# A change to a kernel

A Trainium2 kernel in raw Bass. Each change is traced through the code before it is run; then its result is given, and at the end why.

## The inputs

From the reference program:

~~~python
D_MODEL = 1024
BATCH = 1
SEQ = 256
DEPTH = 2
D_MIX = D_MODEL
MLA_HEADS = 8
NOPE_DIM = 64
ROPE_DIM = 32
V_DIM = 64
QK_DIM = NOPE_DIM + ROPE_DIM
Q_RANK = 256
KV_RANK = 128
MLA_WIDTH = MLA_HEADS * V_DIM
LRU_WIDTH = D_MIX - MLA_WIDTH
LRU_BLOCKS = 8
LRU_BLOCK = LRU_WIDTH // LRU_BLOCKS
CONV_WIDTH = 4
LRU_C = 8.0
IN_SPLITS = (Q_RANK, Q_RANK + KV_RANK, Q_RANK + KV_RANK + ROPE_DIM,
             Q_RANK + KV_RANK + ROPE_DIM + LRU_WIDTH)
IN_COLS = Q_RANK + KV_RANK + ROPE_DIM + 2 * LRU_WIDTH
D_FF = 2816
N_EXPERTS = 8
TOP_K = 2
D_FF_EXPERT = 3584
N_DENSE = (DEPTH + 1) // 2
N_MOE = DEPTH // 2
ROPE_THETA = 10000.0
Q_BLOCK = 128
EPS = 1e-6
kernel_name = "hymba_mla_rglru_moe_adaln_trunk"
~~~

The reference program's inputs, by name, type and shape:

~~~text
x: float32 [1, 256, 1024]
c: float32 [1, 1024]
positions: int32 [1, 256]
w_ada: float32 [2, 2, 1024, 3072]
b_ada: float32 [2, 2, 3072]
norm_gain: float32 [2, 2, 1024]
w_in: float32 [2, 1024, 1440]
latent_gain: float32 [2, 384]
w_q_up: float32 [2, 256, 768]
w_kv_up: float32 [2, 128, 1024]
q_gain: float32 [2, 96]
k_gain: float32 [2, 96]
conv_w: float32 [2, 4, 512]
conv_b: float32 [2, 512]
w_a: float32 [2, 8, 64, 64]
b_a: float32 [2, 512]
w_x: float32 [2, 8, 64, 64]
b_x: float32 [2, 512]
lru_lambda: float32 [2, 512]
out_gain: float32 [2, 1024]
w_out: float32 [2, 1024, 1024]
ffn_w_gate: float32 [1, 1024, 2816]
ffn_w_up: float32 [1, 1024, 2816]
ffn_w_down: float32 [1, 2816, 1024]
router_w: float32 [1, 1024, 8]
moe_w_gate: float32 [1, 8, 1024, 3584]
moe_w_up: float32 [1, 8, 1024, 3584]
moe_w_down: float32 [1, 8, 3584, 1024]
~~~

## The kernel

This version passes the check below. Parts that the changes do not touch are left out, as marked.

~~~python
from contextlib import ExitStack
import numpy as np
import concourse.bass as bass
from concourse import mybir
from concourse.alu_op_type import AluOpType as ALU
F32 = mybir.dt.float32
F32R = mybir.dt.float32r
I32 = mybir.dt.int32
U32 = mybir.dt.uint32
ACT = mybir.ActivationFunctionType
AX = mybir.AxisListType.X
P = 128
# ... lines 13 to 19 left out
SPLITS = 3
# ... lines 21 to 25 left out
def trunk(nc, x_in, c_in, pos_in, w_ada, b_ada, norm_gain, w_in, latent_gain, w_q_up, w_kv_up, q_gain, k_gain,
          conv_w, conv_b, w_a, b_a, w_x, b_x, lru_lambda, out_gain, w_out, ffn_gate, ffn_up, ffn_down,
          router_w, moe_gate, moe_up, moe_down, out):
    _, SEQ, D = x_in.shape
# ... lines 30 to 42 left out
    D_FF = ffn_gate.shape[2]
# ... lines 44 to 46 left out
    NT = SEQ // P
    KD = D // P
    LT = LRU // P
    FW = FT * P
    CHUNKS = D_FF // FW
# ... lines 52 to 57 left out
    with ExitStack() as ctx:
# ... lines 59 to 65 left out
        def sem(name):
            if name not in sems:
                sems[name] = ctx.enter_context(nc.semaphore(name))
            return sems[name]
        ps = ctx.enter_context(nc.psum_tensor("ps", [P, 8, 512], F32))
        PIECE = KD * EW
        HALFP = PIECE // 2
        arena = sb("arena", SLOTS * PIECE)
        CELL = 3 * D
        CELLS = SLOTS * PIECE // CELL
# ... lines 76 to 78 left out
        hT, hTr = (v[:, :].rearrange("p (k n) -> p k n", k=KD) for v in two_views("hT", KD * SEQ))
# ... lines 80 to 88 left out
        colB = sb("colB", 96)
        adav = sb("adav", 4 * 24)[:, :].rearrange("p (a n) -> p a n", a=4)
        adaA = sb("adaA", 4 * KD)[:, :].rearrange("p (a n) -> p a n", a=4)
# ... lines 92 to 103 left out
        wh = splitr[:, 0:SPLITS * HALFP].rearrange("p (s n) -> p s n", s=SPLITS)
        wl = splitr[:, SPLITS * HALFP:].rearrange("p (s n) -> p s n", s=SPLITS)
# ... lines 106 to 114 left out
        xn = part(F, 0, NT, D)
# ... lines 116 to 147 left out
        mT = hT
        ygT = hT
# ... lines 150 to 154 left out
        hh = part(tokensr, 0, KD, SEQ)
        hl = hTr
# ... lines 157 to 161 left out
        hnat = part(F, 0, NT, D)
# ... lines 163 to 168 left out
        yh = part(tokensr, 2 * KD * P, D)
        yl = part(Fr, 2048, D)
        w_tok = rs[:, 32:34]
        w_slot = rs[:, 34:35]
        rowbuf = part(work, 12800, 512)
# ... lines 174 to 176 left out
        ynat = hT[:, 0:KD // 2, :].rearrange("p k n -> p (k n)")
        moe_gate_acc = part(tokens, 2 * D, D)
        moe_gate_bias = tokens[0:1, 0:D]
        gate_row = hT[:, KD // 2:KD, :].rearrange("p k n -> p (k n)")
# ... lines 181 to 186 left out
        SPLIT0, TOKENS = CELLS, CELLS + 2 * SPLITS * HALFP // CELL
        def place(cell, cols):
            if cell < CELLS:
                return arena[:, cell * CELL:cell * CELL + cols]
            if cell < TOKENS:
                return split[:, (cell - SPLIT0) * CELL:(cell - SPLIT0) * CELL + cols]
            return tokens[:, 0:cols]
        units = [("g", 0), ("u", 0)]
        for c in range(1, CHUNKS):
            units += [("g", c), ("u", c), ("d", c - 1)]
# ... lines 197 to 211 stand in the diff
        STEPS += [("gate", 1, k) for k in range(KD)] + [("ada", 2, k) for k in range(KD)]
        STEPS += [("ada", 3, k) for k in range(KD)]
        step = {name: n + 1 for n, name in enumerate(STEPS)}
        late = [("gate", 1, i, None, [("ada_step", step["ada", 1, KD - 1])] if i == 0 else [])
                for i in range(3)]
        late += [("bias", 1, 0, None, [("x_new", NT)])]
        late += [("ada", 2, k, (0, 1, 2, 1, 2, 1, 2, 1)[k],
                  [("ada_step", step["gate", 1, KD - 1] if k == 0 else step["gate", 1, 5] if k < 3 else
# ... lines 220 to 226 stand in the diff
            ("win", 1, 1, 7, [("f_lo", last_unit2)]),
            ("win", 1, 3, 8, []),
            ("win", 1, 2, 2, [("ada_step", step["ada", 2, 6])]),
            ("win", 1, 0, 1, [("ada_step", step["ada", 2, 7])]),
            ("ada", 3, 0, 3, [("f_lo", units.index(("d", 9)) + 1)]),
            ("ada", 3, 1, 4, []),
            ("bias", 2, 0, None, [("f_wused", 3 * CHUNKS)]),
            ("ada", 3, 2, 12, []),
            ("ada", 3, 3, 9, []),
            ("ada", 3, 4, 5, []),
            ("ada", 3, 5, 6, []),
            ("ada", 3, 6, 10, []),
            ("ada", 3, 7, 0, [("grow_ps", 3)]),
            ("small", 1, 0, None, [("wbd_zero", 2)]),
            ("wout", 1, 0, 9, [("ada_step", step["ada", 3, 3])]),
            ("wout", 1, 1, 10, [("ada_step", step["ada", 3, 6])]),
            ("wout", 1, 2, 12, []),
# ... lines 244 to 251 left out
        for i in range(SLOTS):
            fills.append(("moe", 0, i, None, {0: [("rec_ps", 4)], 2: [("rec", 2)], 3: [("rg_ps", 4)], 5: [("wout_done", 13)]}.get(i, [])))
        n_dma = {"ada": 1, "win": 1, "wout": 1, "small": 6}
        landed, total = {}, {}
        for kind, a, i, cell, _ in fills:
# ... lines 257 to 259 left out
        for kind, a, i, cell, _ in late:
            if kind == "ada":
                total["late", cell] = total.get(("late", cell), 0) + 16
                landed[kind, a, i] = (cell, total["late", cell])
        def fill_sem(cell):
            return sem("small_in" if cell is None else f"place{cell}_in")
        def late_sem(cell):
            return sem(f"late{cell}_in")
        def wait_fill(eng, kind, a, i):
            cell, value = landed[kind, a, i]
            eng.wait_ge(late_sem(cell) if (kind, a) == ("ada", 2) else fill_sem(cell), value)
            return cell
        def ada_cols(a):
            return 2 * D if a < 2 else 3 * D
        ffn_gate_bias = place(0, CELL)[0:1, 2 * D:]
        ffn_parts = part(hT.rearrange("p k n -> p (k n)"), 0, NT, 2, 512)
# ... lines 276 to 282 stand in the diff
            k0, n, cell, at = GATE[a][i]
            return (part(place(cell, CELL)[:, at:at + n * D], 0, n, D),
                    w_ada[0, a, k0 * P:(k0 + n) * P, 2 * D:].rearrange("(k p) n -> p k n", p=P))
        def unit(kind, c):
            at = (WORK0 + 2 * (c % 3)) * CELL + "gud".index(kind) * HALFP
            return arena[:, at:at + HALFP]
# ... lines 289 to 310 left out
        def _(sp):
            sp.dma_start(x[:, :, :], x_in[0].rearrange("(t p) d -> p t d", p=P)).then_inc(sem("x_in"), 16)
            def piece(i, e):
# ... lines 314 to 316 left out
                if kind == "d":
                    src = moe_down[0, es, c * EW:(c + 1) * EW, :].rearrange("e (f p) n -> p (e f) n", p=P)
                    dst = part(arena, at, EFT, D)
# ... lines 320 to 324 left out
            for n, (kind, a, i, cell, waits) in enumerate(fills):
# ... lines 326 to 332 left out
                if kind == "ffn":
                    f = slice(i * FW, (i + 1) * FW)
                    for u, src, dims in (("g", ffn_gate[0][:, f].rearrange("(k p) f -> p k f", p=P), (KD, FW)),
                                         ("u", ffn_up[0][:, f].rearrange("(k p) f -> p k f", p=P), (KD, FW)),
                                         ("d", ffn_down[0][f, :].rearrange("(f p) n -> p f n", p=P), (FT, D))):
                        sp.dma_start(part(unit(u, i), 0, *dims), src).then_inc(sem(f"ffn_{u}{i % 3}_in"), 16)
                    continue
                s = fill_sem(cell)
                if kind == "ada":
                    w = ada_cols(a)
                    sp.dma_start(place(cell, w), w_ada[a // 2, a % 2, i * P:(i + 1) * P, 0:w]).then_inc(s, 16)
# ... lines 344 to 358 left out
                else:
                    sp.dma_start(wq, w_q_up[a].rearrange("(k p) n -> p k n", p=P)).then_inc(s, 16)
                    sp.dma_start(wkv, w_kv_up[a]).then_inc(s, 16)
                    for g, w in enumerate((w_a, w_x)):
                        pair = w[a].rearrange("(i two) r c -> two r i c", two=2)
                        for two in range(2):
                            r = slice(64 * two, 64 * two + 64)
# ... lines 366 to 386 left out
        def _(pool):
# ... lines 388 to 395 left out
            for i, f in enumerate(inv_freq):
# ... lines 397 to 404 left out
            g.iota(iota[:, :], pattern=[[1, SEQ + 1]], base=0, channel_multiplier=0,
                   allow_small_or_imprecise_dtypes=True).then_inc(sem("consts"), 1)
# ... lines 407 to 413 stand in the diff
                    pool.wait_ge(sem("setup"), 2)
                g.memset(wbd[:, 0, :, :], 0.0).then_inc(sem("g2"), 1)
# ... lines 416 to 420 left out
                if l == 0:
                    for kind, a, k, cell, waits in late:
                        for name, value in waits:
                            pool.wait_ge(sem(name), value)
                        if kind == "gate":
# ... lines 426 to 428 left out
                        if kind == "bias":
                            g.dma_start(ffn_gate_bias, b_ada[0, 1, 2 * D:].unsqueeze(0))\
                                .then_inc(sem("late_bias_in"), 16)
                            continue
                        g.dma_start(place(cell, 3 * D), w_ada[a // 2, a % 2, k * P:(k + 1) * P, :])\
                            .then_inc(late_sem(cell), 16)
            pool.wait_ge(sem("ada_red"), 4)
            g.dma_start(moe_gate_bias, b_ada[1, 1, 2 * D:].unsqueeze(0)).then_inc(sem("late_bias_in"), 16)
# ... lines 437 to 442 left out
        def _(pe):
            mm = nc.tensor.matmul
            tr = nc.tensor.transpose
            def ada_rows(k):
                w = place(wait_fill(pe, "ada", 0, k), 2 * D)
# ... lines 448 to 450 left out
                last.then_inc(sem("ada_row"), 1)
# ... lines 452 to 455 left out
            def ada_columns(acc, js, bank, last_step):
                pe.wait_ge(sem("ada_step"), last_step)
                for j in js:
                    last = mm(ps[:, bank, j:j + 96], acc[:, j * P:(j + 1) * P], ones[:, 0:96],
                              start=True, stop=True)
# ... lines 461 to 483 stand in the diff
                    last = tr(ps[:, tile_bank(n, t) + j // 4, (j % 4) * P:(j % 4 + 1) * P], xn[:, t, j * P:(j + 1) * P],
                              ident[:, :])
                last.then_inc(sem("xT_ps"), 1)
            def tile_ready(n, t):
                pe.wait_ge(sem("hT_act"), tile_count(n, t))
                pe.wait_ge(sem("hT_dve"), tile_count(n, t))
            def mixer(l):
                if l == 0:
                    pe.wait_ge(sem("cpad"), 2)
# ... lines 493 to 504 stand in the diff
                    gate_row_sums(place(0, CELL)[:, 2 * D:], 6)
                    tile_transposes(2, 1)
# ... lines 507 to 509 left out
                def win(k, a, b):
                    return parts[k // 2][:, k % 2, a:b]
                def latents(t, k):
                    return mm(ps[:, 4 + t, 0:LAT], hT[:, k, t * P:(t + 1) * P], win(k, 0, LAT),
                              start=(k == 0), stop=(k == KD - 1), skip_group_check=True)
                def recurrent(which, k):
                    b0 = (6, 0)[which]
                    for i in range(LT):
                        c0 = LAT + which * LRU + i * P
                        last = mm(ps[:, b0 + i // 2, (i % 2) * SEQ:(i % 2 + 1) * SEQ], win(k, c0, c0 + P),
                                  hT[:, k, :], start=(k == 0 and i % 2 == 0), stop=(k == KD - 1),
                                  skip_group_check=True)
                    return last
                for i in range(4):
                    parts.append(part(place(wait_fill(pe, "win", l, i), 2 * IN_COLS), 0, 2, IN_COLS))
# ... lines 525 to 534 left out
                    if i == 3:
                        last.then_inc(sem("rec_ps"), 1)
# ... lines 537 to 539 left out
                        for c in range(3):
                            for t in range(NT):
                                last = tr(ps[:, 2 + c // 2, (c % 2) * SEQ + t * P:(c % 2) * SEQ + (t + 1) * P],
# ... lines 543 to 546 left out
                    if l == 0 and i == 2:
                        pe.wait_ge(sem("ada_step"), step["gate", 0, KD - 1])
                        gate_row_sums(gacc, 2)
                last.then_inc(sem("rec_ps"), 1)
                pe.wait_ge(sem("cT"), l + 1)
                wait_fill(pe, "small", l, 0)
                for t, (bq, bk) in enumerate(((4, 2), (6, 0))):
# ... lines 554 to 610 left out
                for h in range(H):
                    last = tr(ps[:, 4 + h // 4, (h % 4) * P:(h % 4 + 1) * P], s0[:, h, :], ident[:, :])
                last.then_inc(sem("pT_ps"), 1)
                for half, b0 in ((0, 6), (1, 0)):
                    pe.wait_ge(sem("p"), 3 * l + 2 + half)
                    for kt in range(NT):
                        for h in range(4 * half, 4 * half + 4):
                            last = tr(ps[:, b0 + kt, (h % 4) * P:(h % 4 + 1) * P], s1[:, h, kt * P:(kt + 1) * P],
# ... lines 619 to 624 left out
                last.then_inc(sem("o_ps"), 1)
# ... lines 626 to 630 left out
                        for kt in range(NT):
                            last = mm(ps[:, 7, h * V:(h + 1) * V], PT[:, 1 + kt, h, :], v_sb[:, kt, h * V:(h + 1) * V],
                                      start=(kt == 0), stop=(kt == NT - 1))
# ... lines 634 to 641 stand in the diff
                        last = tr(ps[:, i // 2, (i % 2) * SEQ + t * P:(i % 2) * SEQ + (t + 1) * P],
# ... lines 643 to 651 stand in the diff
                        last = mm(ps[:, bank, :], mT[:, k, t * P:(t + 1) * P],
                                  parts[k // 3][:, k % 3, half * 512:(half + 1) * 512], start=(k == k0),
                                  stop=(k == k0 + LT - 1))
                    last.then_inc(sem("wout_done"), 1)
                pe.wait_ge(sem("mT_a"), 2 * l + 1)
# ... lines 657 to 664 stand in the diff
                    for i in range(LT):
                        last = mm(ps[:, 3, t:t + 1], la[:, i, t * P:(t + 1) * P], ones[:, 0:1],
                                  start=(i == 0), stop=(i == LT - 1))
                last.then_inc(sem("rss_ps"), 1)
                pe.wait_ge(sem("mT_a"), 2 * l + 2)
                for t in range(NT):
                    for half in range(2):
                        if t == 1 and half == 1:
# ... lines 673 to 679 stand in the diff
                    mm(out_, h, xl, start=False, stop=False, skip_group_check=True)
                    return mm(out_, lo, xh, start=False, stop=last_, skip_group_check=True)
                def down_triple(out_, xh, xl, at, first, last_):
                    b, c0 = at
                    h, lo = wh[:, b, c0:c0 + 512], wl[:, b, c0:c0 + 512]
# ... lines 685 to 687 left out
                for n, (kind, c) in enumerate(units):
                    if n == len(units) - 1:
# ... lines 690 to 692 left out
                        ada_reduce(place(0, 3 * D), 2 * KD, 0, step["ada", 2, KD - 1])
                    pe.wait_ge(sem("f_lo"), n + 1)
                    if kind == "d":
                        pe.wait_ge(sem("fl"), c + 1)
                        for t in range(NT):
                            for half in range(2):
                                for f in range(FT):
                                    fs = slice(f * SEQ + t * P, f * SEQ + (t + 1) * P)
                                    last = down_triple(ps[:, 4 + 2 * t + half, :], fh[:, c % 2, fs], fl[:, c % 2, fs],
                                                       (n % SPLITS, f * D + half * 512), c == 0 and f == 0,
                                                       c == CHUNKS - 1 and f == FT - 1)
                                if c == CHUNKS - 1 and (t, half) != (NT - 1, 1):
# ... lines 705 to 707 left out
                    if kind == "g" and c >= 2:
                        pe.wait_ge(sem("f_hid"), c - 1)
# ... lines 710 to 716 stand in the diff
            def experts():
                def logits(t):
                    for k in range(KD):
                        last = mm(ps[:, 2 + t, 0:NE], hT[:, k, t * P:(t + 1) * P], rw[:, k, :],
                                  start=(k == 0), stop=(k == KD - 1))
                    last.then_inc(sem("lg_ps"), 1)
                tile_transposes(3, 0)
# ... lines 724 to 727 left out
                tile_transposes(3, 1)
# ... lines 729 to 733 left out
                for t in range(NT):
                    for j in range(KD):
                        last = tr(ps[:, 4 + 2 * t + j // 4, (j % 4) * P:(j % 4 + 1) * P], hT[:, j, t * P:(t + 1) * P],
# ... lines 737 to 838 left out
            tr(ps[:, 0, P:P + 96], rowsB[0:96, :], ident[0:96, 0:96]).then_inc(sem("cols_ps"), 1)
# ... lines 840 to 847 left out
        def _(act):
# ... lines 849 to 859 left out
            for i, v in enumerate((q_gain, k_gain)):
# ... lines 861 to 863 left out
            for l in range(DEPTH):
                for i, v in enumerate((q_gain, k_gain)):
# ... lines 866 to 869 left out
            A(cact[:, :], colA[:, C0:C0 + KD], ACT.Tanh, scale=0.5).then_inc(sem("a_set"), 1)
            A(m2ls[:, :], colA[:, LM:LM + 8], ACT.Abs).then_inc(sem("a_set"), 1)
            act.wait_ge(sem("a_set"), 2)
            A(m2ls[:, :], m2ls[:, :], ACT.Exp, scale=-1.0).then_inc(sem("a_set"), 1)
# ... lines 874 to 876 left out
            A(identr[:, :], ident[:, :], ACT.Copy).then_inc(sem("a_set"), 1)
            A(maskr, mask, ACT.Copy).then_inc(sem("a_set"), 1)
# ... lines 879 to 883 left out
            def evacuate_tile(n, t):
                act.wait_ge(sem("xT_ps"), tile_count(n, t))
                act.wait_ge(sem("mod"), n + 1)
                for j in range(KD // 2):
# ... lines 888 to 916 stand in the diff
                for t in range(NT):
                    act.wait_ge(sem("cn"), 2 * l + t + 1)
                    for i, (a, b) in enumerate(((0, Q_RANK), (Q_RANK, RAW), (RAW, LAT))):
                        last = A(sq[:, t, a:b], cn[:, t, a:b], ACT.Square, scale=float((b - a) ** -0.5),
# ... lines 921 to 924 left out
                act.wait_ge(sem("rec_ps"), 2 * l + 1)
                A(xp[:, :, TAPS - 1:], bank2(6).rearrange("p (i n) -> p i n", i=LT), ACT.Copy).then_inc(sem("xp"), 1)
                act.wait_ge(sem("xp"), l + 1)
                for i in range(LT):
                    last = A(lx[:, i, :], xp[:, i, 0:SEQ], ACT.Identity, bias=colA[:, CB + 4 * l + i:CB + 4 * l + i + 1],
                             scale=colA[:, CW + 16 * l + i:CW + 16 * l + i + 1])
                last.then_inc(sem("tap0"), 1)
                act.wait_ge(sem("rec_ps"), 2 * l + 2)
                A(gr, bank2(0).rearrange("p (i n) -> p i n", i=LT), ACT.Copy).then_inc(sem("rec_sb"), 1)
                act.wait_ge(sem("rec_sb"), l + 1)
                A(lq, gr, ACT.Square).then_inc(sem("g_sq"), 1)
                def squares(t):
# ... lines 937 to 946 left out
                    A(v_sb[:, t, :].rearrange("p (h n) -> p h n", h=H), kv[:, :, NOPE:NOPE + V], ACT.Copy,
                      scale=rs[:, 33 + 3 * t:34 + 3 * t]).then_inc(sem("v"), 1)
                def turned_q(t, bq):
                    act.wait_ge(sem("qkT_ps"), 4 * l + 2 * t + 1)
                    A(qT[0:QK, :, t * P:(t + 1) * P], ps[0:QK, bq:bq + 2, :].rearrange("p b (h n) -> p (b h) n", h=4),
                      ACT.Copy, scale=gainc[0:QK, 4 + l:5 + l]).then_inc(sem("qT"), 1)
# ... lines 953 to 957 left out
                A(kT[0:QK, :, 0:P], ps[0:QK, 2:4, :].rearrange("p b (h n) -> p (b h) n", h=4), ACT.Copy)\
# ... lines 959 to 961 left out
                def gate_tanh(g, dst):
                    act.wait_ge(sem("rg_ps"), 2 * l + g + 1)
                    for i in range(LT):
                        last = A(dst[:, i, :], ps[:, 2 + i // 2, (i % 2) * SEQ:(i % 2 + 1) * SEQ], ACT.Tanh,
                                 bias=hb[:, g * 8 + l * LT + i:g * 8 + l * LT + i + 1], scale=0.5)
                    last.then_inc(sem("rg"), 1)
                def exps(n, buf, b0, keys, at, heads):
                    act.wait_ge(sem("nmax"), 3 * l + n + 1)
                    per = 512 // keys
                    for h in heads:
                        src = ps[:, b0 + (h - heads[0]) // per, (h % per) * keys:(h % per + 1) * keys]
                        last = A(buf[:, h, :], src, ACT.Exp, bias=mx[:, at + h:at + h + 1], scale=SCALE,
# ... lines 974 to 980 left out
                A(PT[:, 1, 4:8, :].rearrange("p h n -> p (h n)"), ps[:, 0, :], ACT.Copy).then_inc(sem("pT_a"), 1)
                act.wait_ge(sem("rg"), 2 * l + 1)
                for i in range(LT):
                    m = slice(l * LT + i, l * LT + i + 1)
                    last = A(lr[:, i, :], la[:, i, :], ACT.Exp, bias=nm2[:, m], scale=nm2[:, m])
                last.then_inc(sem("lt"), 1)
                for i in range(LT):
                    m = slice(l * LT + i, l * LT + i + 1)
                    last = A(la[:, i, :], la[:, i, :], ACT.Tanh, bias=m2ls[:, m], scale=m2ls[:, m])
                last.then_inc(sem("lt"), 1)
                act.wait_ge(sem("g_arg"), l + 1)
                A(lq, lq, ACT.Tanh, scale=GELU_B).then_inc(sem("g_tanh"), 1)
                act.wait_ge(sem("onT_ps"), l + 1)
                for i in range(2):
                    last = A(mT[:, i, :], ps[:, 0, i * SEQ:(i + 1) * SEQ], ACT.Copy,
                             scale=colA[:, OG + 8 * l + i:OG + 8 * l + i + 1])
# ... lines 997 to 1001 left out
                for t in range(NT):
                    A(part(work, (11776, 12288)[t], H * V), osb[:, t, :, :].rearrange("p h n -> p (h n)"), ACT.Square,
                      accum_out=st[:, t:t + 1]).then_inc(sem("ss_o"), 1)
                root(NT)
                act.wait_ge(sem("rec"), l + 1)
                for i in range(LT):
                    last = A(mT[:, LT + i, :], lx[:, i, :], ACT.Copy,
                             scale=colA[:, OG + 8 * l + LT + i:OG + 8 * l + LT + i + 1])
# ... lines 1010 to 1016 stand in the diff
            def dense():
                def high(n):
                    kind, c = units[n]
                    act.wait_ge(sem(f"ffn_{kind}{c % 3}_in"), 16 * (c // 3 + 1))
# ... lines 1021 to 1031 stand in the diff
                    if kind == "u":
                        act.wait_ge(sem("f_wused"), n + 1)
                        A(f_tg, ps[:, 2 * (c % 2), :], ACT.Tanh, scale=0.5).then_inc(sem("f_tanh"), 1)
                        act.wait_ge(sem("f_hid"), c + 1)
                        A(fh[:, c % 2, :], f_hid, ACT.Copy).then_inc(sem("fh"), 1)
                    if n + SPLITS < len(units):
                        high(n + SPLITS)
                act.wait_ge(sem("grow_ps"), 2)
                A(gacc, bank2(2), ACT.Copy).then_inc(sem("ffn_gate"), 1)
            def experts():
                norm(3)
                high(0, 1)
                for t in range(NT):
                    act.wait_ge(sem("hnat_ps"), t + 1)
                    A(hnat[:, t, :], bank2(4 + 2 * t), ACT.Copy).then_inc(sem("hnat"), 1)
                act.wait_ge(sem("grow_ps"), 4)
                A(gate_row, bank2(0), ACT.Copy).then_inc(sem("gate_row"), 1)
                act.wait_ge(sem("w_dif"), 1)
                A(st[:, 8:10], st[:, 8:10], ACT.Tanh, scale=0.5).then_inc(sem("w_exp"), 1)
                high_h(0)
                high(0, 2)
# ... lines 1053 to 1056 left out
            def high(p, j):
                i = j // 2
                n = NP // SLOTS * p + i // SLOTS + 1
                act.wait_ge(sem(f"piece{piece_slot(i)}_in"), 16 * n)
                act.wait_ge(sem("w_used"), p * HP + j + 1)
                A(wh[:, j % SPLITS, :], piece_half(j), ACT.Copy).then_inc(sem("w_hi"), 1)
            def high_h(p):
                for half in range(2):
                    act.wait_ge(sem("gath_ps"), 2 * p + half + 1)
                    A(hTh[:, half * 4:half * 4 + 4, :].rearrange("p k n -> p (k n)"), ps[:, 2 + half, :], ACT.Copy)\
                        .then_inc(sem("hT_hi"), 1)
            def one_pass(p):
                for j in range(HP):
                    if j == 0:
                        act.wait_ge(sem("y_sb"), p + 1)
                        A(yh, ynat, ACT.Copy).then_inc(sem("yh"), 1)
                    if j == 3:
                        act.wait_ge(sem("spread_ps"), 2 * p + 2)
                        act.wait_ge(sem("swT_ps"), p + 1)
                        A(swTr, ps[:, 7, 0:NT * P], ACT.Copy)
                        A(w_slot, ps[:, 7, NT * P:NT * P + 1], ACT.Copy).then_inc(sem("swT"), 1)
                    if j in silu_after:
                        c = silu_after[j]
                        act.wait_ge(sem("w_used"), p * HP + j + 1 + SPLITS)
                        A(e_tg, ps[:, 2 * (c % 2), :], ACT.Tanh, scale=0.5).then_inc(sem("e_tanh"), 1)
# ... lines 1082 to 1095 left out
        def _(dve):
            v = nc.vector
            chain = [0]
            def link(ins):
                chain[0] += 1
                ins.then_inc(sem("dve"), 1)
                dve.wait_ge(sem("dve"), chain[0])
            roots = [0]
            def steps(kind, a, ks):
                for k in ks:
                    n = step[kind, a, k]
                    if kind == "ada":
                        w = place(wait_fill(dve, "ada", a, k), ada_cols(a))
                        acc = place((0, TOKENS, 0, TOKENS)[a], ada_cols(a))
                    else:
                        if a == 0:
                            dve.wait_ge(sem("gate_in"), 16 * len(GATE[0]))
                        else:
                            dve.wait_ge(sem("late_gate_in"), 16 * len(GATE[1]))
                        k0, _, cell, at = [g for g in GATE[a] if g[0] <= k][-1]
                        w = place(cell, CELL)[:, at + (k - k0) * D:at + (k - k0 + 1) * D]
                        acc = gacc
                    if k == 0:
                        ins = v.tensor_scalar(acc, w, cact[:, 0:1], None, ALU.mult)
                    else:
                        ins = v.scalar_tensor_tensor(out=acc, in0=w, scalar=cact[:, k:k + 1], in1=acc, op0=ALU.mult,
                                                     op1=ALU.add)
                    ins.then_inc(sem("ada_step"), 1)
                    dve.wait_ge(sem("ada_step"), n)
# ... lines 1125 to 1130 left out
            def normalise(n, t):
                dve.wait_ge(sem("ss_n"), 2 * n + t + 1)
                rstd(1, 1.0 / D, t)
                if n == 0:
                    dve.wait_ge(sem("x_in"), 16)
                v.tensor_scalar(xn[:, t, :], x[:, t, :], rs[:, t:t + 1], None, ALU.mult).then_inc(sem("xn"), 1)
# ... lines 1137 to 1140 left out
            v.tensor_copy(colB[:, :], ps[:, 0, P:P + 96]).then_inc(sem("cols_in"), 1)
# ... lines 1142 to 1194 left out
            def modulation(a):
                dve.wait_ge(sem("ada_red"), (1, 2, 3, 4)[a])
                n = 2 * KD
                if a == 0:
                    link(v.tensor_tensor(adav[:, 0, 0:16].rearrange("p (r i) -> p r i", r=4),
# ... lines 1200 to 1206 stand in the diff
            def gate_broadcast(a, bank):
# ... lines 1208 to 1227 stand in the diff
                dve.wait_ge(sem("mod"), n + 1)
                for j in range(KD // 2, KD):
                    last = v.tensor_scalar(hT[:, j, t * P:(t + 1) * P],
                                           ps[:, tile_bank(n, t) + 1, (j - 4) * P:(j - 3) * P],
                                           adaA[:, n, j:j + 1], adav[:, n, j:j + 1], ALU.mult, ALU.add)
                last.then_inc(sem("hT_dve"), 1)
            def down_update(t, half):
# ... lines 1235 to 1238 left out
                cols = slice(512 * half, 512 * half + 512)
# ... lines 1240 to 1256 left out
            def rope(dst, src, tables, shape, tmp):
# ... lines 1258 to 1260 left out
                v.tensor_tensor(dst[:, :, 0:HALF], tmp[0][:, :, 0:HALF], tmp[0][:, :, HALF:ROPE], ALU.subtract)
                link(v.tensor_tensor(dst[:, :, HALF:ROPE], tmp[1][:, :, 0:HALF], tmp[1][:, :, HALF:ROPE], ALU.add))
            def mixer(l):
                norm(2 * l)
                if l == 0:
                    dve.wait_ge(sem("gains_in"), 64)
# ... lines 1267 to 1274 stand in the diff
                for t in range(NT):
                    dve.wait_ge(sem("lat_ps"), 2 * l + t + 1)
                    v.tensor_copy(cn[:, t, :], ps[:, 4 + t, 0:LAT]).then_inc(sem("cn"), 1)
# ... lines 1278 to 1339 left out
                def row_max(n, b0, nb, keys, at):
                    dve.wait_ge(sem("s_ps"), 3 * l + n + 1)
                    m = mx[:, at:at + nb * 512 // keys]
                    link(v.tensor_reduce(m, bank2(b0, nb).rearrange("p (h n) -> p h n", n=keys), AX, ALU.max))
# ... lines 1344 to 1365 left out
                def heads_out(t):
                    dve.wait_ge(sem("o_ps"), 2 * l + t + 1)
# ... lines 1368 to 1375 left out
                dve.wait_ge(sem("onT_ps"), l + 1)
                for c in range(2, LT):
# ... lines 1378 to 1385 stand in the diff
                link(v.scalar_tensor_tensor(out=lr, in0=lq2, scalar=-2.0, in1=lr, op0=ALU.add, op1=ALU.mult))
                dve.wait_ge(sem("rg"), 2 * l + 2)
# ... lines 1388 to 1395 left out
                v.scalar_tensor_tensor(out=lx, in0=lq, scalar=-0.5, in1=gr, op0=ALU.mult, op1=ALU.mult)\
                    .then_inc(sem("rec"), 1)
                def update(t, half, n, scale):
                    bank = (4 + 2 * t + half, 2 * t + half)[n]
                    cols = slice(512 * half, 512 * half + 512)
                    dve.wait_ge(sem("wout_done"), 8 * l + 4 * n + 2 * t + half + 1)
                    link(v.scalar_tensor_tensor(out=yx[:, half, :], in0=ps[:, bank, :], scalar=scale,
# ... lines 1403 to 1405 left out
                        ins.then_inc(sem("x_new"), 1)
                    else:
# ... lines 1408 to 1420 stand in the diff
                        .then_inc(sem("gate_ok"), 1)
# ... lines 1422 to 1451 stand in the diff
                    if kind == "u":
                        dve.wait_ge(sem("f_tanh"), c + 1)
# ... lines 1454 to 1459 left out
                        v.tensor_tensor(fl[:, c % 2, :], f_hid, fh[:, c % 2, :].bitcast(F32), ALU.subtract)\
                            .then_inc(sem("fl"), 1)
                    if n + SPLITS < len(units):
                        low(n + SPLITS)
                    if kind == "u" and c < 2:
                        steps("gate", 1, range(3 * c, 3 * c + 3))
                    if kind == "u" and c == 2:
                        steps("gate", 1, (6,))
# ... lines 1468 to 1470 left out
                        steps("gate", 1, (7,))
                    if kind == "d" and 1 <= c < 1 + KD:
                        steps("ada", 2, (c - 1,))
                modulation(2)
# ... lines 1475 to 1481 left out
            def experts():
                evacuate_tile(3, 1)
# ... lines 1484 to 1551 left out
            def low(p, j):
                dve.wait_ge(sem("w_hi"), p * HP + j + 1)
                v.tensor_tensor(wl[:, j % SPLITS, :], piece_half(j), wh[:, j % SPLITS, :].bitcast(F32),
                                ALU.subtract).then_inc(sem("w_lo"), 1)
            def low_h(p):
                for half in range(2):
                    dve.wait_ge(sem("hT_hi"), 2 * p + half + 1)
                    v.tensor_tensor(hTl[:, half * 4:half * 4 + 4, :].rearrange("p k n -> p (k n)"),
                                    ps[:, 2 + half, :],
                                    hTh[:, half * 4:half * 4 + 4, :].rearrange("p k n -> p (k n)").bitcast(F32),
                                    ALU.subtract).then_inc(sem("hT_lo"), 1)
# ... lines 1563 to 1572 left out
            def one_pass(p):
                for j in range(HP):
                    if j == 0:
                        dve.wait_ge(sem("yh"), p + 1)
                        v.tensor_tensor(yl, ynat, yh.bitcast(F32), ALU.subtract).then_inc(sem("yl"), 1)
# ... lines 1578 to 1591 left out
                    if j in turn_after:
                        c = turn_after[j]
                        dve.wait_ge(sem("fT_hi"), p * ECHUNKS + c + 1)
                        high, low_ = fT_parts(c)
# ... lines 1596 to 1628 left out
~~~

## The check

Each version is built for the chip and then run in the instruction-level simulator with its race detector on. The run must end, and the outputs must be finite and agree with the reference within bounds. A version can fail by a data race, a semaphore race, a deadlock, NaN or inf, wrong values, a read of memory that it has not written, or a refusal by the build. The simulator fills memory that was never written with NaN and refuses most reads of bytes that still belong to an earlier tile.

## Change 1, to the kernel above

~~~diff
--- before.py
+++ after.py
@@ -197,15 +197,19 @@
         units.append(("d", CHUNKS - 1))
         SS0 = (0, 1, 2, TOKENS, 5, 6, 7, 8)
         fills = [("ada", 0, k, c, []) for k, c in enumerate(SS0)]
-        fills += [("win", 0, i, SPLIT0 + i, []) for i in range(4)]
-        fills += [("gate", 0, i, None, [("ada_row", 6)] if i == 3 else []) for i in range(5)]
+        fills += [("win", 0, 0, SPLIT0, [])]
+        fills += [("gate", 0, i, None, []) for i in range(3)]
+        fills += [("win", 0, 1, SPLIT0 + 1, [])]
+        fills += [("gate", 0, i, None, [("ada_row", 6)] if i == 3 else []) for i in (3, 4)]
+        fills += [("win", 0, 2, SPLIT0 + 2, [])]
+        fills += [("ada", 1, k, c, []) for k, c in enumerate((TOKENS, 0, 1))]
+        fills += [("win", 0, 3, SPLIT0 + 3, [])]
         fills += [("bias", 0, 0, None, [])]
+        fills += [("ada", 1, 3, 2, []), ("ada", 1, 4, 8, [("ada_row", 8)])]
         fills += [("small", 0, 0, None, [("wbd_zero", 1)])]
-        fills += [("ada", 1, k, c, w) for k, (c, w) in enumerate((
-            (TOKENS, []), (0, []), (1, []), (2, []), (12, [("rec_ps", 2)])))]
-        fills += [("wout", 0, i, SPLIT0 + i, []) for i in range(3)]
-        fills += [("ada", 1, k, c, w) for k, c, w in (
-            (5, 0, [("ada_step", 8 + 2)]), (6, 1, [("ada_step", 8 + 3)]), (7, 2, [("ada_step", 8 + 4)]))]
+        fills += [("ada", 1, 5, 5, [("ada_step", 6)]), ("ada", 1, 6, 6, [("ada_step", 8)]),
+                  ("ada", 1, 7, 0, [("ada_step", 8 + 2)])]
+        fills += [("wout", 0, i, SPLIT0 + (0, 1, 3)[i], [("rec_ps", 2)] if i == 0 else []) for i in range(3)]
         GATE = (((0, 1, 1, 2 * D), (1, 1, 2, 2 * D), (2, 1, TOKENS, 2 * D), (3, 3, 5, 0), (6, 2, 6, 0)),
                 ((0, 3, 1, 0), (3, 3, 2, 0), (6, 2, 0, 0)))
         STEPS = [("gate", 0, k) for k in range(KD)] + [("ada", 1, k) for k in range(KD)]
@@ -220,7 +224,7 @@
                     step["ada", 2, k - 2])]) for k in range(KD)]
         ffn = [("ffn", 0, c, WORK0 + 2 * (c % 3),
                 [("f_lo", units.index(("d", c - 3)) + 1)] if c >= 3 else
-                ([("o_ps", 2), ("rec", 1)], [], [("wout_done", 5)])[c]) for c in range(CHUNKS)]
+                ([("o_ps", 2), ("rec", 1)], [("ss_o", 2)], [("wout_done", 5)])[c]) for c in range(CHUNKS)]
         fills += ffn
         last_unit2 = units.index(("d", 8)) + 1
         fills += [
@@ -276,7 +280,7 @@
         def tile_bank(n, t):
             return (0 if n == 2 else 4) + 2 * t
         def tile_count(n, t):
-            return (3 if n == 2 else 5) + t
+            return 2 * n + t
         def gate_home(a):
             return place(0, CELL)[:, 2 * D:] if a == 0 else place(11, CELL)[:, 2 * D:]
         def gate_piece(a, i):
@@ -407,7 +411,7 @@
             for l in range(DEPTH):
                 if l:
                     pool.wait_ge(sem("ada_step"), step["ada", 3, 1])
-                    pool.wait_ge(sem("xT_ps"), 4)
+                    pool.wait_ge(sem("xT_ps"), tile_count(2, 1))
                 else:
                     pool.wait_ge(sem("cols_in"), 1)
                     pool.wait_ge(sem("xT_ps"), 1)
@@ -461,23 +465,17 @@
                 return last
             def ada_reduce(acc, n, bank, last_step):
                 ada_columns(acc, range(n), bank, last_step).then_inc(sem("ada_red"), 1)
-            def norm_transposes(n, meanwhile=None):
-                b0 = 4 * (n % 2)
-                for t in range(NT):
-                    pe.wait_ge(sem("xn"), 2 * n + t + 1)
+            def norm_transposes():
+                for t in range(NT):
+                    pe.wait_ge(sem("xn"), t + 1)
                     for j in range(KD):
-                        last = tr(ps[:, b0 + j // 2, (j % 2) * SEQ + t * P:(j % 2) * SEQ + (t + 1) * P],
+                        last = tr(ps[:, j // 2, (j % 2) * SEQ + t * P:(j % 2) * SEQ + (t + 1) * P],
                                   xn[:, t, j * P:(j + 1) * P], ident[:, :])
-                    if t == 0 and meanwhile:
-                        meanwhile()
                 last.then_inc(sem("xT_ps"), 1)
             def gate_row_sums(acc, bank):
                 for half in range(2):
                     last = mm(ps[:, bank + half, :], ones[:, :], acc[:, 512 * half:512 * half + 512], start=True, stop=True)
                 last.then_inc(sem("grow_ps"), 1)
-            def h_ready(n):
-                pe.wait_ge(sem("hT_act"), n + 1)
-                pe.wait_ge(sem("hT_dve"), n + 1)
             def tile_transposes(n, t):
                 pe.wait_ge(sem("xn"), 2 * n + t + 1)
                 for j in range(KD):
@@ -493,12 +491,13 @@
                     for k in range(4):
                         ada_rows(k)
                 if l == 0:
-                    norm_transposes(0)
+                    norm_transposes()
                     for k in range(4, KD):
                         ada_rows(k)
                     pe.wait_ge(sem("row_sb"), 1)
                     row_columns(rowbuf, 6).then_inc(sem("ada_red"), 1)
-                    h_ready(0)
+                    pe.wait_ge(sem("hT_act"), 1)
+                    pe.wait_ge(sem("hT_dve"), 1)
                 else:
                     tile_transposes(2, 0)
                     pe.wait_ge(sem("x_new"), 2 * NT)
@@ -634,8 +633,7 @@
                 last.then_inc(sem("o_ps"), 1)
                 pe.wait_ge(sem("rg"), 2 * l + 1)
                 gates(1, range(LT // 2))
-                if l == 1:
-                    ada_columns(place(TOKENS, 3 * D), range(KD), 5, step["ada", 3, KD - 1])
+                ada_columns(place(TOKENS, 3 * D), range(KD), 5, step["ada", 2 * l + 1, KD - 1])
                 pe.wait_ge(sem("o_sb"), 2 * l + 2)
                 for i in range(LT):
                     for t in range(NT):
@@ -643,9 +641,8 @@
                                   osb[:, t, 2 * i:2 * i + 2, :].rearrange("p a b -> p (a b)"), ident[:, :])
                 last.then_inc(sem("onT_ps"), 1)
                 gates(1, range(LT // 2, LT))
-                if l == 1:
-                    ada_columns(place(TOKENS, 3 * D), range(KD, 2 * KD), 5, step["ada", 3, KD - 1])\
-                        .then_inc(sem("ada_red"), 1)
+                ada_columns(place(TOKENS, 3 * D), range(KD, 2 * KD), 5, step["ada", 2 * l + 1, KD - 1])\
+                    .then_inc(sem("ada_red"), 1)
                 parts = [part(place(wait_fill(pe, "wout", l, i), 3 * D), 0, 3, D) for i in range(3)]
                 def project(t, half, k0, bank):
                     for k in range(k0, k0 + LT):
@@ -657,8 +654,8 @@
                 pe.wait_ge(sem("mT_d"), l + 1)
                 for t in range(NT):
                     for half in range(2):
-                        if l == 1 and t == 0 and half == 1:
-                            pe.wait_ge(sem("mod"), 4)
+                        if t == 0 and half == 1:
+                            pe.wait_ge(sem("mod"), 2 * l + 2)
                         project(t, half, 0, 4 + 2 * t + half)
                 pe.wait_ge(sem("recsq"), l + 1)
                 for t in range(NT):
@@ -673,7 +670,8 @@
                             pe.wait_ge(sem("ms"), rec_ms[l])
                         project(t, half, LT, 2 * t + half)
             def dense():
-                norm_transposes(1, lambda: ada_reduce(place(TOKENS, 3 * D), 2 * KD, 0, step["ada", 1, KD - 1]))
+                tile_transposes(1, 0)
+                tile_transposes(1, 1)
                 def triple(out_, w, xh, xl, first, last_):
                     h, lo = (s[:, w[0], w[1]:w[1] + P] for s in (wh, wl))
                     mm(out_, h, xh, start=first, stop=False, skip_group_check=True)
@@ -710,7 +708,7 @@
                     for f in range(FT):
                         for k in range(KD):
                             if n == 0 and f == 0 and k % 4 == 0:
-                                pe.wait_ge(sem("hl"), k // 4 + 1)
+                                pe.wait_ge(sem("hl"), NT + k // 4 + 1)
                             last = triple(ps[:, 2 * (c % 2) + (kind == "u"), f * SEQ:(f + 1) * SEQ],
                                           (n % SPLITS, k * FW + f * P), hh[:, k, :], hl[:, k, :], k == 0, k == KD - 1)
                     last.then_inc(sem("f_wused"), 1)
@@ -888,29 +886,27 @@
                     last = A(hT[:, j, t * P:(t + 1) * P], ps[:, tile_bank(n, t), j * P:(j + 1) * P], ACT.Identity,
                              bias=adav[:, n, j:j + 1], scale=adaA[:, n, j:j + 1])
                 last.then_inc(sem("hT_act"), 1)
-            def norm(n, meanwhile=None):
-                if n == 0:
-                    act.wait_ge(sem("x_in"), 16)
+            def sum_squares(n):
                 for t in range(NT):
                     if n:
                         act.wait_ge(sem("x_new"), 2 * (n - 1) + t + 1)
                     A(xn[:, t, :], x[:, t, :], ACT.Square, accum_out=st[:, t:t + 1]).then_inc(sem("ss_n"), 1)
                     root(1, t)
+            def norm(n):
                 if n == 0:
-                    act.wait_ge(sem("ada_row"), KD)
-                    A(rowbuf, ps[:, 7, :], ACT.Copy).then_inc(sem("row_sb"), 1)
-                if n >= 2:
+                    act.wait_ge(sem("x_in"), 16)
+                sum_squares(n)
+                if n:
                     for t in range(NT):
                         evacuate_tile(n, t)
                     return
-                if meanwhile:
-                    meanwhile()
-                act.wait_ge(sem("xT_ps"), n + 1)
-                act.wait_ge(sem("mod"), n + 1)
-                b0 = 4 * (n % 2)
+                act.wait_ge(sem("ada_row"), KD)
+                A(rowbuf, ps[:, 7, :], ACT.Copy).then_inc(sem("row_sb"), 1)
+                act.wait_ge(sem("xT_ps"), 1)
+                act.wait_ge(sem("mod"), 1)
                 for j in range(KD // 2):
-                    last = A(hT[:, j, :], ps[:, b0 + j // 2, (j % 2) * SEQ:(j % 2 + 1) * SEQ], ACT.Identity,
-                             bias=adav[:, n, j:j + 1], scale=adaA[:, n, j:j + 1])
+                    last = A(hT[:, j, :], ps[:, j // 2, (j % 2) * SEQ:(j % 2 + 1) * SEQ], ACT.Identity,
+                             bias=adav[:, 0, j:j + 1], scale=adaA[:, 0, j:j + 1])
                 last.then_inc(sem("hT_act"), 1)
             def mixer(l):
                 norm(2 * l)
@@ -1010,7 +1006,11 @@
                 last.then_inc(sem("mT_a"), 1)
                 A(la, lx, ACT.Square).then_inc(sem("recsq"), 1)
                 root(NT, 4)
-                if l == 1:
+                if l == 0:
+                    act.wait_ge(sem("ffn_g0_in"), 16)
+                    act.wait_ge(sem("wout_done"), 4)
+                    A(wh[:, 0, :], unit("g", 0), ACT.Copy).then_inc(sem("f_hi"), 1)
+                else:
                     act.wait_ge(sem("piece0_in"), 16)
                     act.wait_ge(sem("wout_done"), 12)
                     A(wh[:, 0, :], piece_half(0), ACT.Copy).then_inc(sem("w_hi"), 1)
@@ -1021,11 +1021,13 @@
                     if n >= SPLITS:
                         act.wait_ge(sem("f_wused"), n - SPLITS + 1)
                     A(wh[:, n % SPLITS, :], unit(kind, c), ACT.Copy).then_inc(sem("f_hi"), 1)
-                norm(1, lambda: high(0))
-                for half, ready in enumerate(("hT_act", "hT_dve")):
-                    act.wait_ge(sem(ready), 2)
-                    A(hh[:, 4 * half:4 * half + 4, :], hT[:, 4 * half:4 * half + 4, :], ACT.Copy)\
-                        .then_inc(sem("hh"), 1)
+                sum_squares(1)
+                for t in range(NT):
+                    evacuate_tile(1, t)
+                    for half, ready in enumerate(("hT_act", "hT_dve")):
+                        act.wait_ge(sem(ready), tile_count(1, t))
+                        A(hh[:, 4 * half:4 * half + 4, t * P:(t + 1) * P], hT[:, 4 * half:4 * half + 4, t * P:(t + 1) * P],
+                          ACT.Copy).then_inc(sem("hh"), 1)
                 high(1)
                 high(2)
                 for n, (kind, c) in enumerate(units):
@@ -1200,7 +1202,7 @@
                                          ps[:, 6, 0:32].rearrange("p (i r) -> p r i", i=4)[:, 0:4, :],
                                          colB[:, 0:16].rearrange("p (r i) -> p r i", r=4), ALU.add))
                 else:
-                    link(v.tensor_tensor(adav[:, a, 0:n], ps[:, (0, 0, 0, 5)[a], 0:n], colB[:, 24 * a:24 * a + n], ALU.add))
+                    link(v.tensor_tensor(adav[:, a, 0:n], ps[:, (0, 5, 0, 5)[a], 0:n], colB[:, 24 * a:24 * a + n], ALU.add))
                 v.scalar_tensor_tensor(out=adaA[:, a, :], in0=adav[:, a, 8:16], scalar=1.0,
                                        in1=colA[:, NG + 8 * a:NG + 8 * a + 8], op0=ALU.add, op1=ALU.mult)\
                     .then_inc(sem("mod"), 1)
@@ -1208,20 +1210,17 @@
                 dve.wait_ge(sem("grow_ps"), a + 1)
                 dve.wait_ge(sem("bias_in"), 16 * (a // 2 + 1))
                 v.tensor_tensor(gate_home(a), bank2(bank), gate_home(a), ALU.add).then_inc(sem("gate_ok"), 1)
-            def norm(n, meanwhile=None):
-                if n == 2:
+            def norm(n):
+                if n:
                     for t in range(NT):
-                        evacuate_tile(2, t)
+                        evacuate_tile(n, t)
                     return
-                modulation(n)
-                if meanwhile:
-                    meanwhile()
-                dve.wait_ge(sem("xT_ps"), n + 1)
-                dve.wait_ge(sem("mod"), n + 1)
-                b0 = 4 * (n % 2)
+                modulation(0)
+                dve.wait_ge(sem("xT_ps"), 1)
+                dve.wait_ge(sem("mod"), 1)
                 for j in range(KD // 2, KD):
-                    last = v.tensor_scalar(hT[:, j, :], ps[:, b0 + j // 2, (j % 2) * SEQ:(j % 2 + 1) * SEQ],
-                                           adaA[:, n, j:j + 1], adav[:, n, j:j + 1], ALU.mult, ALU.add)
+                    last = v.tensor_scalar(hT[:, j, :], ps[:, j // 2, (j % 2) * SEQ:(j % 2 + 1) * SEQ],
+                                           adaA[:, 0, j:j + 1], adav[:, 0, j:j + 1], ALU.mult, ALU.add)
                 last.then_inc(sem("hT_dve"), 1)
             def evacuate_tile(n, t):
                 dve.wait_ge(sem("xT_ps"), tile_count(n, t))
@@ -1267,8 +1266,9 @@
                 rope_tables(l)
                 if l == 0:
                     steps("gate", 0, range(KD))
-                    steps("ada", 1, range(3))
+                    steps("ada", 1, range(6))
                     gate_broadcast(0, 2)
+                    steps("ada", 1, (6, 7))
                 else:
                     gate_broadcast(2, 6)
                     steps("ada", 3, range(KD))
@@ -1378,8 +1378,7 @@
                     last = v.tensor_scalar(mT[:, c, :], ps[:, 1, (c - 2) * SEQ:(c - 1) * SEQ],
                                            colA[:, OG + 8 * l + c:OG + 8 * l + c + 1], None, ALU.mult)
                 last.then_inc(sem("mT_d"), 1)
-                if l == 1:
-                    modulation(3)
+                modulation(2 * l + 1)
                 dve.wait_ge(sem("g_tanh"), l + 1)
                 v.scalar_tensor_tensor(out=gr, in0=lq, scalar=1.0, in1=gr, op0=ALU.add, op1=ALU.mult)\
                     .then_inc(sem("lq_free"), 1)
@@ -1408,13 +1407,9 @@
                         link(ins)
                 dve.wait_ge(sem("ss_o"), 2 * l + 2)
                 rstd(NT, 1.0 / (H * V))
-                if l == 0:
-                    steps("ada", 1, (3, 4))
                 for t in range(NT):
                     for half in range(2):
                         update(t, half, 0, rs[:, t:t + 1])
-                    if l == 0:
-                        steps("ada", 1, (5 + t,))
                 if l == 1:
                     dve.wait_ge(sem("late_bias_in"), 32)
                     v.tensor_tensor(moe_gate_acc[0:1, :], moe_gate_acc[0:1, :], moe_gate_bias, ALU.add)\
@@ -1422,30 +1417,34 @@
                 dve.wait_ge(sem("rss_ps"), l + 1)
                 rstd(NT, 1.0 / LRU, 4, ps[:, 3, 0:NT])
                 assert rec_ms[l] == roots[0]
-                if l == 0:
-                    steps("ada", 1, (7,))
                 update(0, 0, 1, rs[:, 4:5])
                 if l == 1:
                     low(0, 0)
+                else:
+                    dve.wait_ge(sem("f_hi"), 1)
+                    v.tensor_tensor(wl[:, 0, :], unit("g", 0), wh[:, 0, :].bitcast(F32), ALU.subtract)\
+                        .then_inc(sem("f_lo"), 1)
                 update(0, 1, 1, rs[:, 4:5])
                 update(1, 0, 1, rs[:, 5:6])
                 normalise(2 * l + 1, 0)
                 update(1, 1, 1, rs[:, 5:6])
-                if l == 1:
-                    evacuate_tile(3, 0)
+                evacuate_tile(2 * l + 1, 0)
                 normalise(2 * l + 1, 1)
             def dense():
                 def low(n):
                     dve.wait_ge(sem("f_hi"), n + 1)
                     v.tensor_tensor(wl[:, n % SPLITS, :], unit(*units[n]), wh[:, n % SPLITS, :].bitcast(F32),
                                     ALU.subtract).then_inc(sem("f_lo"), 1)
-                norm(1, lambda: low(0))
-                dve.wait_ge(sem("hT_dve"), 2)
-                for half in range(2):
-                    hs = slice(4 * half, 4 * half + 4)
-                    dve.wait_ge(sem("hh"), half + 1)
-                    v.tensor_tensor(hl[:, hs, :], hT[:, hs, :], hh[:, hs, :].bitcast(F32), ALU.subtract)\
-                        .then_inc(sem("hl"), 1)
+                def low_tokens(t):
+                    ts = slice(t * P, (t + 1) * P)
+                    for half in range(2):
+                        hs = slice(4 * half, 4 * half + 4)
+                        dve.wait_ge(sem("hh"), 2 * t + half + 1)
+                        v.tensor_tensor(hl[:, hs, ts], hT[:, hs, ts], hh[:, hs, ts].bitcast(F32), ALU.subtract)\
+                            .then_inc(sem("hl"), 1)
+                low_tokens(0)
+                evacuate_tile(1, 1)
+                low_tokens(1)
                 low(1)
                 low(2)
                 for n, (kind, c) in enumerate(units):
~~~

### Trace

1. The diff in order.
 - Fill list: `win`, `gate`, `ada 1`, `wout` reordered. `ada 1` cells become TOKENS, 0, 1, 2, 8, 5, 6, 0; `wout` goes to SPLIT0+0, +1, +3.
 - `ffn` fill 1 gains `("ss_o", 2)`.
 - `tile_count` becomes 2n+t; Pool waits `xT_ps` for `tile_count(2, 1)`.
 - PE: `norm_transposes` is for norm 0 only; `h_ready` is inlined; `ada_columns` into bank 5 and the `mod` wait now run in both layers; `dense` uses `tile_transposes(1, t)` on banks 4-7; the `hl` wait gains NT.
 - ACT: `sum_squares` is split out, `wh[:, 0]` is written at the end of mixer 0, and `hh` is written per tile.
 - DVE: `modulation(1)` reads bank 5 in mixer 0, all `ada 1` steps move early, `wl[:, 0]` is written early, and `hl` is per tile.

2. Tile counters. Norm 0 raises `xT_ps`, `hT_act`, `hT_dve` once each. Norm 1 now raises each twice (2, 3), norm 2 gives 4, 5 and norm 3 gives 6, 7. `2 * n + t` gives 2, 3, 4, 5, 6, 7. Pool's old 4 was the second tile of norm 2; `tile_count(2, 1)` is 5, the same event. Counters agree.

3. Early cell reuse. TOKENS held `ada 0,3`, cells 0, 1, 2 held rows 0-2. `ada 1,0..3` stand behind gate piece 3 on SP, which waited `("ada_row", 6)`, so rows 0..5 were read. Cell 8 held row 7; its fill waits `("ada_row", 8)`. Cell 5 held gate k=3..5 and waits `ada_step` 6 (gate k=5 is step 6). Cell 6 held gate k=6, 7 and waits 8. Cell 0 held `ada 1,1`, step 10, and waits `8 + 2`. These fills are 2D wide, so gate pieces 0-2 at column 2D and `gate_home(0)` at 2D of cell 0 are untouched.

4. Fill semaphores. Cell 0 goes 16 (`ada 0,0`), 32 (`ada 1,1`), 48 (`ada 1,7`). The third is issued only after step 10, which had waited 32; the second only after row 0 had waited 16. No two DMAs on it are in flight together, the case the Trainium skill's DMA page warns about. Cells 5, 6, 8 have 16 then 32 with the same separation. Closed.

5. Could ACT scratch overwrite cell 8, 5 or 6 while DVE still accumulates? ACT writes `sq` after `act.wait_ge(sem("cn"), 2 * l + t + 1)`, and `xp`, `gr`, `lq` follow on its queue. DVE raises `cn` after `steps("ada", 1, (6, 7))`. So every step has finished. `rowbuf` is written after `ada_row` 8 and is not in a new place. The base of `work` is in left-out lines, but in layer 1 cells 8, 5 and 6 carry `win 1,3`, `ada 3,4` and `ada 3,5` at the same stage.

6. Can the early steps deadlock? `gate_broadcast(0, 2)` needs `grow_ps` 1. PE raises it after win piece 2 and `ada_step` 8, needing neither `cn` nor steps 9..16. Fills 5-7 stand behind `small`, which waits `wbd_zero` 1; Pool needs `xT_ps` 1, `cols_in` and `setup`, all early. `ada 1,7` needs step 10, fed by fills already issued. `wout` waits `rec_ps` 2, which PE reaches from win 3. No cycle.

7. Late gate DMAs start at `ada_step` 16, now much earlier. They fill cells 1, 2 (3D wide) and cell 0 columns 0..2D. The last reads there are steps 11, 12-and-earlier and 16; the old gate pieces at 2D ended by step 8. `gate_home(0)` survives. The bias over it still waits `x_new` NT.

8. The old order reached ffn 0 and 1 only after `ada_step` 12, which followed DVE's `ss_o` wait. That block is gone. ACT writes squares at work 11776 and 12288. With `ada 3,0` after unit d9 going to cell 3, WORK0 appears to be 3, so ffn 1 covers work 6144..12288 and meets the first square; the new `("ss_o", 2)` orders it. ffn 0 covers work 0..6144 behind `o_ps` 2 and `rec` 1. Layer 1's moe slots over the same bytes use `rec` 2, `rg_ps` 4 and `wout_done` 13 and no `ss_o`. Closed as far as printed lines show.

9. Bank 5 in mixer 0. `ada_columns(place(TOKENS, 3 * D), ...)` waits step 16 and uses columns up to 15+96 = 111. It raises `ada_red` to 2 after `row_columns` raised 1; the dense reduce gives 3, mixer 1 gives 4, matching `(1, 2, 3, 4)[a]`. DVE `modulation(1)` reads `(0, 5, 0, 5)[1]` = 5. PE waits `mod` ≥ 2 before `project(0, 1, 0, 5)`. DVE reaches modulation after `mT_d`, which PE needs first; neither waits on the other backwards. The engine pair on bank 5 is ordered.

10. Early `wh[:, 0]`. HALFP is FT·D = 2048 with FW 256, so it covers split 0..2048, inside wout part 0. PE reads k=0..2 there only in the first projections; ACT waits `wout_done` 4, all of them. Later projections read parts 1 and 2, at 3072..6144 and 9216..12288. `wl[:, 0]` is 6144..8192, in SPLIT0+2, empty since `rec_ps` 2. That is why part 2 moved. Had it stayed in +2, DVE would have destroyed k=6; it does not.

11. The `f_hi` wait on DVE follows `update(0, 0, 1)`. ACT's branch follows `root(NT, 4)`, for which DVE's `rstd` has been issued. `ffn_g0` needs `rec` and `o_ps` only. `f_hi` 1 and `f_lo` 1 replace the old `high(0)` and `low(0)`; dense resumes at 1 and 2.

12. Norm 1 tiles. `normalise(1, 0)` gives `xn` 3, PE transposes into banks 4, 5, last read by updates earlier on DVE. DVE's `evacuate_tile(1, 0)` needs `xT_ps` 2 and `mod` 2. Writing hT, which aliases mT, is safe since PE's transposes follow its projections. ACT's second root needs DVE's `normalise(1, 1)`, which depends only on PE. Then `xn` 4 and banks 6, 7.

13. `hh` rises 1, 2 for tile 0 and 3, 4 for tile 1; DVE waits `2 * t + half + 1`. `hl` overlays hT, but each slice is subtracted after ACT's copy of it, and tile 1 lies in other columns. PE waits `hl` 3, then 4: all of tile 0 plus the matching half of tile 1. `hh` overlays TOKENS, whose last PE read precedes `xT_ps` 2. Banks 4-7 are reused by the down units only after those evacuations.

14. The removed `h_ready` has no printed remaining caller, and `norm(2)`, `norm(3)` take the tile paths. The riskiest new access is the early write of `wh[:, 0]` and `wl[:, 0]` over the split cells; `wout_done` 4 and the move of wout part 2 to SPLIT0+3 close it. The forecast is a pass, with left-out absolute counts and scratch offsets the remaining risk.

Verdict before the run: it passes the check (chance of passing: 80 in 100).

### Result

The version passed the check.

## Why change 1 passed

A near version failed with a data race:

~~~text
RaceCondition: Single-core race (core 0)
WRITE(arena) without proper synchronization with prior op WRITE(arena) which is Activation instruction #96, but this WRITE is only synchronized with Activation instructions through #95. The current op is SDMA packets on HWDGE queue of SP (qSPDynamicHW) engines 0,1,2,3,4,5,6,7,8,9,10,11,12,13,14,15 (#41 on engine 0).
Prior Instruction I-3624 : ACT Activation out=[dt.float32@arena_set+20992:[[28672, 128], [1, 512]], dt.float32@st_set:[[48, 128], [1, 1]]] in=[dt.float32@F_set+1792:[[3724, 128], [1, 512]], 0, 1, 0] func=ActivationFunctionType.Square  update:S[ss_o]++1
[cut]
~~~

From that version to this one:

~~~diff
--- before.py
+++ after.py
@@ -225,5 +225,5 @@
         ffn = [("ffn", 0, c, WORK0 + 2 * (c % 3),
                 [("f_lo", units.index(("d", c - 3)) + 1)] if c >= 3 else
-                ([("o_ps", 2), ("rec", 1)], [], [("wout_done", 5)])[c]) for c in range(CHUNKS)]
+                ([("o_ps", 2), ("rec", 1)], [("ss_o", 2)], [("wout_done", 5)])[c]) for c in range(CHUNKS)]
         fills += ffn
         last_unit2 = units.index(("d", 8)) + 1
~~~

The easiest place to break was the scratch of the two Square activations at the end of mixer 0. They write `part(work, (11776, 12288)[t], H * V)`, and ffn fill 1 loads over part of that scratch.

The near version's message gives the write at `arena_set+20992`, 512 wide. Since 20992 − 11776 = 9216 = 3 · 3072, `work` begins at cell 3. Fill 1 starts at cell 5, element 15360, and its three pieces of 2048 end at 21504. The first square, 20992..21504, lies in its `d` piece. The second starts at 21504, just past it.

Before the change, SP reached the ffn fills only after `("ada_step", 8 + 4)`. DVE produced that step after `dve.wait_ge(sem("ss_o"), 2 * l + 2)`. The new order's `ada_step` waits before the ffn fills are on steps 6, 8 and 10, all reached before `cn`, and its wait on `rec_ps` 2 does not follow `ss_o` either, so this cover is gone.

In the near version fill 1 had `[]`, and the detector reported the SP packets against Activation #96, whose update is `S[ss_o]++1`. `[("ss_o", 2)]` differs in just that place and puts both squares before the load. The rule, from the message, is that a DMA overwriting an engine's output must be ordered after that write. The Trainium skill's overview likewise calls unsynced concurrent access to the same memory a hazard.

On a chip. No chip run of this version is shown, and a pass in the simulator leaves that open.

The trace in hindsight. The forecast was right. Step 8 decided it: it found the cover lost with the old `ada_step` 12 wait, placed ffn 1 over work 6144..12288 and closed the overlap with `("ss_o", 2)`. One clause of step 12 is false: `normalise(1, 1)` does not depend only on PE, since `dve.wait_ge(sem("ss_n"), 2 * n + t + 1)` also waits for ACT's second Square. That Square is issued before ACT's second root, so no cycle follows and the conclusion stands. The message confirms the inferred base, since 20992 − 11776 is three cells. Step 14 ranked the early `wh`/`wl` writes as riskiest, while the near run shows the square scratch as a real break. Steps 5 and 8 rested partly on left-out offsets and on an inferred `WORK0`; the pass settles those doubts for the simulator. The version without the move of wout part 2 is not run.

To carry over. When DMA fills are reordered or their waits relaxed, list what each removed semaphore wait ordered indirectly for later fills on the same queue, scratch writes of other engines included. Then compare the byte ranges of those fills with that scratch.
